# A change to a kernel

A Trainium2 kernel in Tile. Each change is traced through the code before it is run; then its result is given, and at the end why.

## The inputs

From the reference program:

~~~python
D_MODEL = 1024
BATCH = 1
SEQ = 1024
DEPTH = 2
N_MIXERS = 2
N_A_LAYERS = (DEPTH + 1) // 2
N_B_LAYERS = DEPTH // 2
DN_HEADS = 8
DN_HEAD_DIM = 128
DN_KEY = DN_HEADS * DN_HEAD_DIM
DN_VAL = DN_HEADS * DN_HEAD_DIM
DN_QKV = 2 * DN_KEY + DN_VAL
DN_IN = DN_QKV + DN_VAL + 2 * DN_HEADS
DN_CONV = 4
DN_CHUNK = 64
CF_CH = D_MODEL
CF_KERNEL = 31
FF_DIM = 4 * D_MODEL
ALPHA = (2.0 * DEPTH) ** 0.25
BETA_INIT = (8.0 * DEPTH) ** -0.25
N_MOD = 6
LN_EPS = 1e-5
RMS_EPS = 1e-6
L2_EPS = 1e-6
kernel_name = "hybrid_gdn_conformer_deepnorm_adaln"
_drawn_inputs = setup_inputs
def setup_inputs(seed: int = 0) -> dict:
    key = jax.random.key(seed)
    ks = jax.random.split(key, 24)
    nrm = jax.random.normal
    f32 = jnp.float32
    x = nrm(ks[0], (BATCH, SEQ, D_MODEL), f32)
    c = nrm(ks[1], (BATCH, D_MODEL), f32)
    ada_w = nrm(ks[2], (DEPTH, D_MODEL, N_MOD * D_MODEL), f32) * (0.1 * D_MODEL ** -0.5)
    ada_b = nrm(ks[3], (DEPTH, N_MOD * D_MODEL), f32) * 0.01
    ln_g = 1.0 + 0.01 * nrm(ks[4], (DEPTH, 2, D_MODEL), f32)
    ln_b = 0.01 * nrm(ks[5], (DEPTH, 2, D_MODEL), f32)
    dn_w_in = nrm(ks[6], (N_A_LAYERS, D_MODEL, DN_IN), f32) * D_MODEL ** -0.5
    dn_conv_w = nrm(ks[7], (N_A_LAYERS, DN_CONV, DN_QKV), f32) * DN_CONV ** -0.5
    dn_a_log = jnp.log(jax.random.uniform(ks[8], (N_A_LAYERS, DN_HEADS), f32, 1.0, 16.0))
    dt = jnp.exp(jax.random.uniform(ks[9], (N_A_LAYERS, DN_HEADS), f32, float(np.log(1e-3)), float(np.log(1e-1))))
    dn_dt_bias = dt + jnp.log(-jnp.expm1(-dt))
    dn_norm_w = 1.0 + 0.01 * nrm(ks[10], (N_A_LAYERS, DN_HEAD_DIM), f32)
    dn_w_out = nrm(ks[11], (N_A_LAYERS, DN_VAL, D_MODEL), f32) * (BETA_INIT * DN_VAL ** -0.5)
    cf_w_in = nrm(ks[12], (N_B_LAYERS, D_MODEL, 2 * CF_CH), f32) * D_MODEL ** -0.5
    cf_dw_w = nrm(ks[13], (N_B_LAYERS, CF_KERNEL, CF_CH), f32) * CF_KERNEL ** -0.5
    cf_dw_b = 0.01 * nrm(ks[14], (N_B_LAYERS, CF_CH), f32)
    cf_ln_g = 1.0 + 0.01 * nrm(ks[15], (N_B_LAYERS, CF_CH), f32)
    cf_ln_b = 0.01 * nrm(ks[16], (N_B_LAYERS, CF_CH), f32)
    cf_w_out = nrm(ks[17], (N_B_LAYERS, CF_CH, D_MODEL), f32) * (BETA_INIT * CF_CH ** -0.5)
    ff_w1 = nrm(ks[18], (DEPTH, D_MODEL, FF_DIM), f32) * D_MODEL ** -0.5
    ff_w2 = nrm(ks[19], (DEPTH, FF_DIM, D_MODEL), f32) * (BETA_INIT * FF_DIM ** -0.5)
    return {"x": x, "c": c, "ada_w": ada_w, "ada_b": ada_b, "ln_g": ln_g, "ln_b": ln_b,
            "dn_w_in": dn_w_in, "dn_conv_w": dn_conv_w, "dn_a_log": dn_a_log,
            "dn_dt_bias": dn_dt_bias, "dn_norm_w": dn_norm_w, "dn_w_out": dn_w_out,
            "cf_w_in": cf_w_in, "cf_dw_w": cf_dw_w, "cf_dw_b": cf_dw_b, "cf_ln_g": cf_ln_g,
            "cf_ln_b": cf_ln_b, "cf_w_out": cf_w_out, "ff_w1": ff_w1, "ff_w2": ff_w2}
def setup_inputs(seed=0):
    import zlib
    import numpy as np
    out = dict(_drawn_inputs(seed))
    spreads = {}
    factors = {'ada_b': 4.273,
     'ln_g': 2.77,
     'dn_norm_w': 36.327,
     'cf_dw_b': 8.0,
     'cf_ln_g': 64.0,
     'cf_ln_b': 64.0,
     'ln_b': 6.63}
    for name, (base, spread) in spreads.items():
        noise = np.random.default_rng([zlib.crc32(name.encode()), seed]).standard_normal(out[name].shape)
        drawn = base * np.exp(spread * noise) if base else spread * noise
        out[name] = __import__('jax').numpy.asarray(drawn.astype(out[name].dtype))
    for name, factor in factors.items():
        out[name] = (out[name] * factor).astype(out[name].dtype)
    return out
~~~

## The kernel

This version passes the check below.

~~~python
from contextlib import ExitStack
import numpy as np
import concourse.bass as bass
import concourse.tile as tile
from concourse import mybir
from concourse._compat import with_exitstack
F32 = mybir.dt.float32
F32R = mybir.dt.float32r
AF = mybir.ActivationFunctionType
ALU = mybir.AluOpType
PSUM = bass.MemoryType.PSUM
DRAM = bass.MemoryType.DRAM
P = 128
D = 1024
S = 1024
KT = D // P
HALF = 512
NH = 8
NCH = S // P
NC2 = NCH // 2
CONV = 4
CFK = 31
FF = 4096
ALPHA = 4.0 ** 0.25
LN_EPS = 1e-5
RMS_EPS = 1e-6
L2_EPS = 1e-6
NB = 16
SKEW0 = 4
SKEW1 = 5
C_ADAB = 0
C_LNG = C_ADAB + 96
C_LNB = C_LNG + 32
C_CONV = C_LNB + 32
C_NORM = C_CONV + 96
C_DW = C_NORM + 1
C_DWB = C_DW + 8 * CFK
C_CG = C_DWB + 8
C_CB = C_CG + 8
NCOLS = C_CB + 8
K_ID = 0
K_TRI = 1
K_STR = 2
K_LOW = 3
NCONST = 4
CONSTW = NCONST * P + NB * NB + 8
_mark = lambda s: None
@with_exitstack
def tile_hybrid(ctx, tc, xT, c, adaT, cols, rows, gates, w_gate, w_dn, w_dno, w_cf, w_cfo,
                w_1, w_2, consts, out):
    nc = tc.nc
    ve, sc, te, gp = nc.vector, nc.scalar, nc.tensor, nc.gpsimd
    uid = [0]
    def nm(s):
        uid[0] += 1
        return f"{s}_{uid[0]}"
    class Bufs:
        def __init__(self, name, **tags):
            self.stack = ExitStack()
            self.pool, self.tags = self.stack.enter_context(tc.tile_pool(name=name, bufs=1)), tags
        def __call__(self, tag, n=HALF, dt=F32, p=P):
            return self.pool.tile([p, n] if isinstance(n, int) else [p] + n, dt, name=nm(tag), tag=tag,
                                  bufs=self.tags.get(tag, 1))
        def close(self):
            self.stack.close()
    cb = Bufs("const")
    hb = Bufs("act", tz=3, lo=20)
    wb = Bufs("weights", raw=3, whi=2, wlo=2)
    sm = Bufs("small", st=2, mv=2, rs=2, nb=2, ssn=2, nk=2, br2=6, eq=6, gl=6, ss=3, Rt=2, vt=2)
    dr = ctx.enter_context(tc.tile_pool(name="dr", bufs=1, space=DRAM))
    pstack = ExitStack()
    banks = {}
    def psum_phase(**tags):
        pstack.close()
        banks["pool"] = pstack.enter_context(tc.tile_pool(name=nm("psum"), bufs=1, space=PSUM))
        banks.update(tags)
    def bank(tag):
        return banks["pool"].tile([P, HALF], F32, name=nm(tag), tag=tag, bufs=banks[tag])
    psum_phase(pd=2, pp=2, pi0=1, pi1=1, ps=2)
    def blk(j):
        return slice(j * P, (j + 1) * P)
    def half_of(hf):
        return slice(hf * HALF, (hf + 1) * HALF)
    mod = [[cb(f"mod{l}_{j}", KT) for j in range(6)] for l in range(2)]
    condb = cb("condb", D)
    def raw_tile(ap):
        raw = wb("raw", 1024)
        nc.sync.dma_start(raw, ap)
        return raw
    def ada(l, j, k):
        raw = raw_tile(adaT[l, j * KT + k])
        ve.tensor_tensor_reduce(out=raw, in0=raw, in1=condb, op0=ALU.mult, op1=ALU.add,
                                scale=1.0, scalar=0.0, accum_out=mod[l][j][:, k:k + 1])
        a = C_ADAB + l * 48 + j * KT + k
        m = mod[l][j][:, k:k + 1]
        ve.scalar_tensor_tensor(m, m, 1.0 if j in (1, 2, 4, 5) else 0.0, col[:, a:a + 1], op0=ALU.add, op1=ALU.add)
    ada_left = [(0, j, k) for j in (2, 3, 4, 5) for k in range(KT)] + [(1, j, k) for j in range(6) for k in range(KT)]
    def ada_some(n):
        for _ in range(min(n, len(ada_left))):
            ada(*ada_left.pop(0))
    def load_w(ap):
        raw = raw_tile(ap)
        hi = wb("whi", 1024, F32R)
        sc.copy(hi, raw)
        lo = wb("wlo", 1024, F32R)
        ve.tensor_tensor(lo, raw, hi.bitcast(F32), op=ALU.subtract)
        return hi, lo
    def mm3(ps, w, off, acts):
        n = len(acts)
        for i, (ah, al) in enumerate(acts):
            s_ = slice(off + i * P, off + (i + 1) * P)
            te.matmul(ps, lhsT=w[0][:, s_], rhs=ah, start=(i == 0), stop=False)
            te.matmul(ps, lhsT=w[0][:, s_], rhs=al, start=False, stop=False)
            te.matmul(ps, lhsT=w[1][:, s_], rhs=ah, start=False, stop=(i == n - 1))
    H = [[None] * KT, [None] * KT]
    AX = [[None] * KT, [None] * KT]
    def ax_tile(k, hf):
        return hb(f"ax{k}_{hf}")
    def lo_of(lo, x32, hi):
        ve.tensor_tensor(lo, x32, hi.bitcast(F32), op=ALU.subtract)
    def put_h(k, hf, hi_op, x32):
        hi, lo = hb(f"hh{k}_{hf}", dt=F32R), hb("lo", dt=F32R)
        hi_op(hi)
        lo_of(lo, x32, hi)
        H[hf][k] = (hi, lo)
    def power(o, i, e):
        gp.tensor_tensor(o, i, expo[e][:, 0:i.shape[1]], op=ALU.pow)
    def resid(ps, k, hf, g):
        ve.scalar_tensor_tensor(AX[hf][k], ps, g[:, k:k + 1], AX[hf][k], op0=ALU.mult, op1=ALU.add)
    _mark('ada0')
    nc.sync.dma_start(condb, c.broadcast_to([P, D]))
    sc.activation(condb, condb, AF.Silu)
    col = cb("col", NCOLS)
    nc.sync.dma_start(col, cols)
    def h0(k, hf):
        t = hb("tz")
        nc.sync.dma_start(t, xT[k][:, half_of(hf)])
        s_, b_ = mod[0][1][:, k:k + 1], mod[0][0][:, k:k + 1]
        x32 = hb("tz")
        sc.activation(x32, t, AF.Identity, bias=b_, scale=s_)
        put_h(k, hf, lambda hi: sc.activation(hi, t, AF.Identity, bias=b_, scale=s_), x32)
    for k in range(KT):
        ada(0, 0, k)
        ada(0, 1, k)
        h0(k, 0)
    kcl = cb("kcl", CONSTW)
    nc.sync.dma_start(kcl, consts)
    kc = kcl[:, 0:NCONST * P].rearrange("p (n m) -> p n m", m=P)
    low16 = kc[:, K_LOW, :]
    eye = kcl[:, NCONST * P:NCONST * P + NB * NB]
    blk_mask = kcl[:, NCONST * P + NB * NB:]
    gate_c = cb("gate_c", [2, NH])
    nc.sync.dma_start(gate_c, gates.rearrange("(o a) h -> o a h", o=1).broadcast_to([P, 2, NH]))
    ident = kc[:, K_ID, :]
    ones = cb("ones", 1)
    gp.memset(ones, 1.0)
    expo = {}
    for e in (0.5, -0.5):
        expo[e] = cb(nm("expo"), NC2)
        gp.memset(expo[e], e)
    dp = Bufs("dnp")
    db = Bufs("dn", pre=2, k=4, q=4, v=2, NT=2, VT=2, W=2, A=2, X=2, T=1, Xc=2)
    VC = [P, NC2, P]
    GS = [P, NH, NC2]
    nea = dp("nea", NH)
    sc.activation(nea, gate_c[:, 0, :], AF.Exp)
    ve.tensor_scalar(nea, nea, -1.0, None, op0=ALU.mult)
    hist = dp("hist", [24, CONV - 1])
    gp.memset(hist, 0.0)
    states = [dp(f"S{h}", P) for h in range(NH)]
    beta, gam, negam, kdec, gdr = {}, {}, {}, {}, {}
    def v3(t):
        return t.rearrange("p (c m) -> p c m", m=P)
    def bc_col(t2d):
        return t2d.unsqueeze(2).broadcast_to(VC)
    def flat(t):
        return t.rearrange("p h c -> p (h c)")
    def token_gates(hf):
        gw = load_w(w_gate)
        ps = bank("pd")
        mm3(ps, gw, 0, H[hf])
        gt = hb("tz")
        sc.copy(gt[0:16, :], ps[0:16, :])
        gps = bank("pp")
        for j in range(NC2):
            te.transpose(gps[:, j * 16:(j + 1) * 16], gt[0:16, blk(j)], ident[0:16, 0:16])
        gv = gps[:, 0:64].rearrange("p (c t h) -> p t h c", t=2, h=NH)
        def tile_(name):
            return dp(f"{name}{hf}", [NH, NC2])
        b_, gx, gy, gz, gq, gcol = [tile_(n) for n in ("beta", "gx", "gy", "gz", "gq", "gcol")]
        sc.activation(b_, gv[:, 0], AF.Sigmoid)
        ve.tensor_tensor(gx, gv[:, 1], gate_c[:, 1, :].unsqueeze(2).broadcast_to(GS), op=ALU.add)
        ve.tensor_scalar(gy, gx, -1.0, None, op0=ALU.mult)
        ve.tensor_tensor(gy, gx, gy, op=ALU.min)
        sc.activation(gy, gy, AF.Exp)
        ve.tensor_scalar(gz, gy, 2.0, None, op0=ALU.add)
        ve.reciprocal(gz, gz)
        ve.tensor_mul(gy, gy, gz)
        ve.tensor_mul(gz, gy, gy)
        ve.tensor_scalar(gq, gz, 2.0 / 19.0, 2.0 / 17.0, op0=ALU.mult, op1=ALU.add)
        for t_ in range(15, 0, -2):
            ve.tensor_mul(gq, gq, gz)
            ve.tensor_scalar(gq, gq, 2.0 / t_, None, op0=ALU.add)
        ve.tensor_mul(gq, gq, gy)
        ve.scalar_tensor_tensor(gq, gx, 0.0, gq, op0=ALU.max, op1=ALU.add)
        ve.tensor_tensor(gcol, gq, nea.unsqueeze(2).broadcast_to(GS), op=ALU.mult)
        n = NH * NC2
        ps = bank("pp")
        te.matmul(ps[:, 0:n], lhsT=kc[:, K_TRI, :], rhs=flat(gcol), start=True, stop=True)
        te.matmul(ps[:, n:2 * n], lhsT=kc[:, K_STR, :], rhs=flat(gcol), start=True, stop=True)
        gm, ng, kd = [tile_(x) for x in ("gam", "negam", "kdec")]
        ve.tensor_copy(flat(gm), ps[:, 0:n])
        sc.activation(flat(kd), ps[:, n:2 * n], AF.Exp)
        sc.activation(ng, gm, AF.Exp)
        ve.tensor_scalar(ng, ng, -1.0, None, op0=ALU.mult)
        ps = bank("pp")
        te.transpose(ps[0:n, 0:P], flat(gm), ident)
        grow = dp("grow", P, p=n)
        ve.tensor_copy(grow, ps[0:n, 0:P])
        d = dr.tile([NH, HALF], F32, name=nm("gdr"))
        nc.sync.dma_start(d.rearrange("h (c p) -> (h c) p", p=P), grow)
        beta[hf], gam[hf], negam[hf], kdec[hf], gdr[hf] = b_, gm, ng, kd, d
    def conv_tile(nt, hf, tag):
        w = load_w(w_dn[nt])
        ada_some(1)
        ps = bank("pd")
        mm3(ps, w, 0, H[hf])
        pre = db("pre", HALF + CONV - 1)
        gp.tensor_copy(pre[:, 0:CONV - 1], hist[:, nt, :])
        sc.copy(pre[:, CONV - 1:], ps)
        if hf == 0:
            gp.tensor_copy(hist[:, nt, :], pre[:, HALF:])
        a = db(tag)
        b_ = C_CONV + nt * CONV
        sc.activation(a, ps, AF.Copy, scale=col[:, b_ + 3:b_ + 4])
        for j in range(3):
            ve.scalar_tensor_tensor(a, pre[:, j:j + HALF], col[:, b_ + j:b_ + j + 1], a,
                                    op0=ALU.mult, op1=ALU.add)
        sc.activation(a, a, AF.Silu)
        return a
    def head_prep(h, hf, k, q, v):
        ps = bank("pp")
        for i, t in enumerate((k, q)):
            sq = db("sq")
            sc.activation(sq, t, AF.Square)
            for j in range(NC2):
                te.matmul(ps[:, i * NC2 + j:i * NC2 + j + 1], lhsT=sq[:, blk(j)], rhs=ones, start=True, stop=True)
        ssn = sm("ssn", [2, NC2])
        ve.tensor_scalar(flat(ssn), ps[:, 0:2 * NC2], L2_EPS, None, op0=ALU.add)
        nk = sm("nk", NC2)
        power(nk, ssn[:, 0, :], 0.5)
        br2 = sm("br2", NC2)
        ve.reciprocal(br2, ssn[:, 0, :])
        ve.tensor_mul(br2, br2, beta[hf][:, h, :])
        eq = sm("eq", NC2)
        ve.tensor_scalar(eq, ssn[:, 1, :], RMS_EPS * P, None, op0=ALU.mult)
        gb = db("gb")
        nc.sync.dma_start(gb, gdr[hf][h:h + 1, :].broadcast_to([P, HALF]))
        E = hb(f"ax{h % 3}_{1 - hf}")
        ve.tensor_tensor(v3(E), v3(gb), bc_col(gam[hf][:, h, :]), op=ALU.subtract)
        gp.affine_select(v3(E), v3(E), pattern=[[0, NC2], [1, P]], compare_op=ALU.is_ge, fill=-1.0e30,
                         base=0, channel_multiplier=-1)
        sc.activation(E, E, AF.Exp)
        sc.activation(gb, gb, AF.Exp)
        gl = sm("gl", NC2)
        gp.tensor_copy(gl, v3(gb)[:, :, P - 1])
        NT = db("NT")
        g = bank("pp")
        for j in range(NC2):
            te.matmul(g[:, blk(j)], lhsT=k[:, blk(j)], rhs=k[:, blk(j)], start=True, stop=True)
        for j in range(NC2):
            ve.scalar_tensor_tensor(NT[:, blk(j)], g[:, blk(j)], br2[:, j:j + 1], E[:, blk(j)],
                                    op0=ALU.mult, op1=ALU.mult)
        g = bank("pp")
        for j in range(NC2):
            te.matmul(g[:, blk(j)], lhsT=k[:, blk(j)], rhs=q[:, blk(j)], start=True, stop=True)
        ve.tensor_tensor(E, g, E, op=ALU.mult)
        ve.tensor_tensor(q, q, gb, op=ALU.mult)
        kd, vn = hb(f"ax{6 + h % 2}_{1 - hf}"), hb("lo")
        ps = bank("pp")
        for j in range(NC2):
            te.transpose(ps[:, blk(j)], k[:, blk(j)], ident)
        ve.tensor_tensor(v3(kd), v3(ps), bc_col(kdec[hf][:, h, :]), op=ALU.mult)
        ps = bank("pp")
        for j in range(NC2):
            te.transpose(ps[:, blk(j)], v[:, blk(j)], ident)
        ve.tensor_tensor(v3(vn), v3(ps), bc_col(nk), op=ALU.mult)
        return br2, eq, gl, E, kd, vn, NT
    def head_inv(h, hf, NT):
        pi = f"pi{h % 2}"
        d_in = dr.tile([P, HALF], F32, name=nm("d_in"), tag="d_in", bufs=2)
        nc.sync.dma_start(d_in, NT)
        A, X, T = db("A", [NB, NB], p=32), db("X", [NB, NB], p=32), db("T", [NB, NB], p=32)
        for ch in range(NC2):
            diag = bass.AP(d_in.tensor, d_in.offset + ch * P, [[NB * HALF + NB, 8], [HALF, NB], [1, NB]])
            nc.sync.dma_start(A[ch * 8:(ch + 1) * 8], diag)
        gp.tensor_copy(X, eye[0:32].rearrange("p (a b) -> p a b", a=NB))
        for i in range(NB - 1):
            sh = [32, i + 1, NB - 1 - i]
            t = T[:, 0:i + 1, i + 1:]
            ve.tensor_tensor(t, X[:, 0:i + 1, i:i + 1].broadcast_to(sh), A[:, i:i + 1, i + 1:].broadcast_to(sh),
                             op=ALU.mult)
            ve.tensor_tensor(X[:, 0:i + 1, i + 1:], X[:, 0:i + 1, i + 1:], t, op=ALU.subtract)
        d_out = dr.tile([32, NB * NB], F32, name=nm("d_out"), tag="d_out", bufs=2)
        nc.sync.dma_start(d_out, X.rearrange("p a b -> p (a b)"))
        Xc = db("Xc", [NC2, NB])
        nc.sync.dma_start(Xc, bass.AP(d_out.tensor, d_out.offset, [[NB, P], [8 * NB * NB, NC2], [1, NB]]))
        V, VT, W = hb(f"ax{3 + h % 3}_{1 - hf}"), db("VT"), db("W")
        sh = [P, NC2, 8, NB]
        ve.tensor_tensor(V.rearrange("p (c j b) -> p c j b", c=NC2, j=8), Xc.unsqueeze(2).broadcast_to(sh),
                         blk_mask.unsqueeze(1).unsqueeze(3).broadcast_to(sh), op=ALU.mult)
        def transposed(n):
            ps = bank(pi)
            for j in range(NC2):
                te.transpose(ps[0:n, j * n:(j + 1) * n], V[0:n, j * P:j * P + n], ident[0:n, 0:n])
            sc.copy(VT[0:n].rearrange("p (c m) -> p c m", c=NC2)[:, :, 0:n],
                    ps[0:n, 0:NC2 * n].rearrange("p (c m) -> p c m", c=NC2))
        def at(t, j, r, c, n):
            return t[r:r + n, j * P + c:j * P + c + n]
        transposed(P)
        ps = bank(pi)
        for j in range(NC2):
            te.matmul(ps[:, blk(j)], lhsT=NT[:, blk(j)], rhs=VT[:, blk(j)], start=True, stop=True)
        ve.tensor_tensor(v3(W), v3(ps), low16.unsqueeze(1).broadcast_to(VC), op=ALU.mult)
        ps = bank(pi)
        for j in range(NC2):
            te.matmul(ps[:, blk(j)], lhsT=W[:, blk(j)], rhs=V[:, blk(j)], start=True, stop=True)
        ve.tensor_tensor(V, V, ps, op=ALU.subtract)
        for b_, n in ((32, P), (64, 64)):
            transposed(n)
            w = bank(pi)
            for j in range(NC2):
                for r in range(0, P, 2 * b_):
                    te.matmul(at(w, j, r + b_, r, b_), lhsT=at(NT, j, r, r + b_, b_), rhs=at(VT, j, r, r, b_),
                              start=True, stop=True)
            for r in range(0, P, 2 * b_):
                sc.copy(v3(W)[r + b_:r + 2 * b_, :, r:r + b_], v3(w)[r + b_:r + 2 * b_, :, r:r + b_])
            x = bank(pi)
            for j in range(NC2):
                for r in range(0, P, 2 * b_):
                    te.matmul(at(x, j, r, r + b_, b_), lhsT=at(W, j, r + b_, r, b_), rhs=at(V, j, r + b_, r + b_, b_),
                              start=True, stop=True)
            for r in range(0, P, 2 * b_):
                sc.activation(v3(V)[r:r + b_, :, r + b_:r + 2 * b_], v3(x)[r:r + b_, :, r + b_:r + 2 * b_], AF.Copy,
                              scale=-1.0)
        return V
    def head_scan(h, hf, k, q, V, br2, eq, gl, E, kd, vn):
        o_tok = db("o")
        ss = sm("ss", NC2)
        St = states[h]
        for j in range(NC2):
            ch = hf * NC2 + j
            cs = blk(j)
            if ch == 0:
                Rt = vn[:, cs]
            else:
                pp = bank("ps")
                te.matmul(pp[:, 0:P], lhsT=k[:, cs], rhs=St, start=True, stop=True)
                Rt = sm("Rt", P)
                ve.scalar_tensor_tensor(Rt, pp[:, 0:P], negam[hf][:, h, j:j + 1], vn[:, cs], op0=ALU.mult, op1=ALU.add)
            pu = bank("ps")
            te.matmul(pu[:, 0:P], lhsT=V[:, cs], rhs=Rt, start=True, stop=True)
            vt = sm("vt", P)
            ve.tensor_scalar(vt, pu[:, 0:P], br2[:, j:j + 1], None, op0=ALU.mult)
            po = bank("ps")
            if ch:
                te.matmul(po[:, 0:P], lhsT=q[:, cs], rhs=St, start=True, stop=False)
            te.matmul(po[:, 0:P], lhsT=E[:, cs], rhs=vt, start=(ch == 0), stop=True)
            if ch < NCH - 1:
                pS = bank("ps")
                te.matmul(pS[:, 0:P], lhsT=kd[:, cs], rhs=vt, start=True, stop=True)
                if ch == 0:
                    ve.tensor_copy(St, pS[:, 0:P])
                else:
                    ve.scalar_tensor_tensor(St, St, gl[:, j:j + 1], pS[:, 0:P], op0=ALU.mult, op1=ALU.add)
            sc.copy(o_tok[:, cs], po[:, 0:P])
            sc.activation(po[:, 0:P], po[:, 0:P], AF.Square, accum_out=ss[:, j:j + 1])
        ve.scalar_tensor_tensor(ss, ss, 1.0 / P, eq, op0=ALU.mult, op1=ALU.add)
        power(ss, ss, -0.5)
        ve.tensor_tensor(v3(o_tok), v3(o_tok), bc_col(ss), op=ALU.mult)
        ps = bank("ps")
        for j in range(NC2):
            te.transpose(ps[:, blk(j)], o_tok[:, blk(j)], ident)
        AX[hf][h] = ax_tile(h, hf)
        sc.copy(AX[hf][h], ps)
    def head(h, hf):
        _mark(f'proj{hf}{h}')
        k, q, v = conv_tile(8 + h, hf, "k"), conv_tile(h, hf, "q"), conv_tile(16 + h, hf, "v")
        _mark(f'prep{hf}{h}')
        br2, eq, gl, E, kd, vn, NT = head_prep(h, hf, k, q, v)
        _mark(f'inv{hf}{h}')
        V = head_inv(h, hf, NT)
        _mark(f'scan{hf}{h}')
        head_scan(h, hf, k, q, V, br2, eq, gl, E, kd, vn)
    def out_gate(hf):
        for h in range(NH):
            w = load_w(w_dn[24 + h])
            ps = bank("pd")
            mm3(ps, w, 0, H[hf])
            z = hb("tz")
            sc.activation(z, ps, AF.Silu)
            ve.scalar_tensor_tensor(AX[hf][h], z, col[:, C_NORM:C_NORM + 1], AX[hf][h], op0=ALU.mult, op1=ALU.mult)
        for h in range(NH):
            put_h(h, hf, lambda hi: sc.copy(hi, AX[hf][h]), AX[hf][h])
    for hf in range(2):
        _mark(f'gates{hf}')
        token_gates(hf)
        for h in range(NH):
            head(h, hf)
            if hf == 0:
                _mark('h0B')
                h0(h, 1)
        _mark(f'z{hf}')
        out_gate(hf)
    db.close()
    dp.close()
    psum_phase(pd=4, pp=2, ps=2)
    lb = Bufs("ln", tl=2)
    def ln_tok(r, tt):
        st = sm("st", [2, 6])
        pss = []
        for g in range(2):
            ps = bank("pp")
            for j in range(4):
                te.transpose(ps[:, blk(j)], r[g * 4 + j][:, blk(tt)], ident)
            ve.bn_stats(st[:, g, :], ps)
            pss.append(ps)
        mv = sm("mv", 2)
        ve.bn_aggr(mv, st)
        rs = sm("rs", 1)
        gp.tensor_scalar(rs, mv[:, 1:2], LN_EPS, None, op0=ALU.add)
        power(rs, rs, -0.5)
        nb = sm("nb", 1)
        ve.scalar_tensor_tensor(nb, mv[:, 0:1], -1.0, rs, op0=ALU.mult, op1=ALU.mult)
        xn = [hb("lo"), hb("lo")]
        for g in range(2):
            sc.activation(xn[g], pss[g], AF.Identity, bias=nb, scale=rs)
        return xn
    def ln_back(r, evac):
        xs = [ln_tok(r, tt) for tt in range(4)]
        for k in range(KT):
            ps = bank("ps")
            for tt in range(4):
                te.transpose(ps[:, blk(tt)], xs[tt][k // 4][:, blk(k % 4)], ident)
            evac(k, ps)
    def mod_cols(l, which):
        a = (l * 2 + which) * KT
        g, b = col[:, C_LNG + a:C_LNG + a + KT], col[:, C_LNB + a:C_LNB + a + KT]
        shift, scale = (mod[l][3], mod[l][4]) if which == 0 else (mod[l + 1][0], mod[l + 1][1])
        o = cb(f"lnc{l}_{which}", [4, KT])
        ve.tensor_mul(o[:, 0], g, scale)
        ve.tensor_mul(o[:, 1], b, scale)
        ve.tensor_add(o[:, 1], o[:, 1], shift)
        ve.tensor_scalar(o[:, 2], g, ALPHA, None, op0=ALU.mult)
        ve.tensor_scalar(o[:, 3], b, ALPHA, None, op0=ALU.mult)
        return o
    def ln_mod(hf, o):
        r = list(AX[hf])
        def evac(k, ps):
            sg, sb, ag, ab = [o[:, i, k:k + 1] for i in range(4)]
            h32 = lb("tl")
            ve.tensor_scalar(h32, ps, sg, sb, op0=ALU.mult, op1=ALU.add)
            put_h(k, hf, lambda hi: sc.activation(hi, ps, AF.Identity, bias=sb, scale=sg), h32)
            AX[hf][k] = ax_tile(k, hf)
            sc.activation(AX[hf][k], ps, AF.Identity, bias=ab, scale=ag)
        ln_back(r, evac)
    def out_proj(w_dram, g, hf):
        for k in range(KT):
            w = load_w(w_dram[k])
            ps = bank("pd")
            mm3(ps, w, 0, H[hf])
            resid(ps, k, hf, g)
    def mlp_up(mb, l, ci, halves):
        _mark(f'm{l}_up{halves}')
        hid = {hf: [] for hf in halves}
        for f in range(4):
            w = load_w(w_1[l, ci * 4 + f])
            for hf in halves:
                ps = bank("pd")
                mm3(ps, w, 0, H[hf])
                r = hb("tz")
                sc.activation(r, ps, AF.Relu)
                s_ = mb("ts")
                ve.scalar_tensor_tensor(s_, ps, 0.0, r, op0=ALU.max, op1=ALU.mult)
                hi, lo = mb("xh", dt=F32R), mb("xl", dt=F32R)
                sc.copy(hi, s_)
                lo_of(lo, s_, hi)
                hid[hf].append((hi, lo))
        return hid
    def mlp_down(l, ci, hid):
        _mark(f'm{l}_dn{tuple(hid)}')
        for dp_ in range(KT // 2):
            w = load_w(w_2[l, ci, dp_])
            for j in range(2):
                for hf in hid:
                    ps = bank("pd")
                    mm3(ps, w, j * 512, hid[hf])
                    resid(ps, dp_ * 2 + j, hf, mod[l][5])
    def mlp(mb, l, ci, *halves):
        mlp_down(l, ci, mlp_up(mb, l, ci, halves))
    _mark('dno0')
    o00 = mod_cols(0, 0)
    for hf in range(2):
        for k in range(KT):
            AX[hf][k] = ax_tile(k, hf)
            nc.sync.dma_start(AX[hf][k], xT[k][:, half_of(hf)])
            gp.tensor_scalar(AX[hf][k], AX[hf][k], ALPHA, None, op0=ALU.mult)
        _mark(f'dno{hf}')
        out_proj(w_dno, mod[0][2], hf)
        _mark(f'ln00_{hf}')
        ln_mod(hf, o00)
    mb = Bufs("mlp0", xh=8, xl=8, ts=2)
    mlp(mb, 0, 0, 0)
    mlp(mb, 0, 0, 1)
    for ci in range(1, SKEW0):
        mlp(mb, 0, ci, 0, 1)
        _mark('ada1')
        ada_some(100 if ci == SKEW0 - 1 else 16)
    o01, o10 = mod_cols(0, 1), mod_cols(1, 0)
    mb.close()
    mb = Bufs("cf", xh=4, xl=4, ts=2, cv=10, u=5)
    CV = [[None] * KT, [None] * KT]
    chist = cb("chist", [KT, CFK - 1])
    gp.memset(chist, 0.0)
    def cf_in(hf, ct):
        _mark(f'cfin{hf}')
        wv, wg = load_w(w_cf[ct]), load_w(w_cf[KT + ct])
        pv, pg = bank("pd"), bank("pd")
        mm3(pv, wv, 0, H[hf])
        mm3(pg, wg, 0, H[hf])
        sg = hb("tz")
        sc.activation(sg, pg, AF.Sigmoid)
        u = mb("u", HALF + CFK - 1)
        gp.tensor_copy(u[:, 0:CFK - 1], chist[:, ct, :])
        ve.tensor_tensor(u[:, CFK - 1:], pv, sg, op=ALU.mult)
        if hf == 0:
            gp.tensor_copy(chist[:, ct, :], u[:, HALF:])
        _mark(f'conv{hf}')
        at = tc.cur_priority
        tc.cur_priority = at + 4000
        cv = mb("cv")
        b_ = C_DW + ct * CFK
        sc.activation(cv, u[:, CFK - 1:], AF.Identity, bias=col[:, C_DWB + ct:C_DWB + ct + 1],
                      scale=col[:, b_ + CFK - 1:b_ + CFK])
        for j in range(CFK - 1):
            ve.scalar_tensor_tensor(cv, u[:, j:j + HALF], col[:, b_ + j:b_ + j + 1], cv, op0=ALU.mult, op1=ALU.add)
        tc.cur_priority = at
        CV[hf][ct] = cv
    def ln_silu(hf):
        def evac(k, ps):
            s_ = lb("tl")
            sc.activation(s_, ps, AF.Silu, bias=col[:, C_CB + k:C_CB + k + 1], scale=col[:, C_CG + k:C_CG + k + 1])
            put_h(k, hf, lambda hi: sc.copy(hi, s_), s_)
        ln_back(CV[hf], evac)
    def cf_out(hf):
        _mark(f'lncf{hf}')
        ln_silu(hf)
        _mark(f'cfo{hf}')
        out_proj(w_cfo, mod[1][2], hf)
        _mark(f'ln10_{hf}')
        ln_mod(hf, o10)
    def ln01(hf):
        _mark(f'ln01_{hf}')
        ln_mod(hf, o01)
    def pieces(l, ci, hf):
        h_ = {}
        def up():
            h_.update(mlp_up(mb, l, ci, (hf,)))
        return [up, lambda: mlp_down(l, ci, h_)]
    for ci in range(SKEW0, 8):
        mlp(mb, 0, ci, 0)
    ln01(0)
    fill = [p_ for ci in range(SKEW0, 8) for p_ in pieces(0, ci, 1)]
    for p_ in fill[:2]:
        p_()
    fill = fill[2:]
    for ct in range(KT):
        cf_in(0, ct)
        if fill:
            fill.pop(0)()
            if not fill:
                ln01(1)
    fill = [p_ for ci in range(SKEW1) for p_ in pieces(1, ci, 0)]
    for ct in range(3):
        cf_in(1, ct)
    cf_out(0)
    for ct in range(3, 5):
        cf_in(1, ct)
    for ct in range(5, KT):
        fill.pop(0)()
        cf_in(1, ct)
    for p_ in fill[:-2]:
        p_()
    cf_out(1)
    for p_ in fill[-2:]:
        p_()
    for ci in range(SKEW1):
        mlp(mb, 1, ci, 1)
    mb.close()
    mb = Bufs("mlp1", xh=8, xl=8, ts=2)
    for ci in range(SKEW1, 7):
        mlp(mb, 1, ci, 0, 1)
    mlp(mb, 1, 7, 0)
    h7 = mlp_up(mb, 1, 7, (1,))
    mlp_down(1, 7, h7)
    mb.close()
    mb = Bufs("fin")
    rw = [[mb(f"rw{i}{g}") for g in range(2)] for i in range(2)]
    for i in range(2):
        for g in range(2):
            nc.sync.dma_start(rw[i][g], rows[i:i + 1, half_of(g)].broadcast_to([P, HALF]))
    for hf in range(2):
        _mark(f'fin{hf}')
        for tt in range(4):
            xn = ln_tok(AX[hf], tt)
            t0 = (hf * 4 + tt) * P
            for g in range(2):
                ve.tensor_mul(xn[g], xn[g], rw[0][g])
                gp.tensor_tensor(xn[g], xn[g], rw[1][g], op=ALU.add)
                nc.sync.dma_start(out[t0:t0 + P, half_of(g)], xn[g])
    mb.close()
    lb.close()
    pstack.close()
    for b in (sm, wb, hb, cb):
        b.close()
def _wtiles(w):
    k, n = w.shape
    return np.ascontiguousarray(w.reshape(k // P, P, n // P, P).transpose(2, 1, 0, 3)).reshape(n // P, P, k)
def _cols(v):
    return v.reshape(-1, P).T
def _consts():
    i = np.arange(P)
    r, c_ = i[:, None], i[None, :]
    m = [r == c_, r <= c_, r > c_, ((r // NB) % 2 == 1) & (c_ // NB == r // NB - 1),
         np.broadcast_to(np.eye(NB).reshape(1, -1), (P, NB * NB)), r // NB == np.arange(8)[None, :]]
    return np.concatenate([a.astype(np.float32) for a in m], axis=1)
def layout(x, c, ada_w, ada_b, ln_g, ln_b, dn_w_in, dn_conv_w, dn_a_log, dn_dt_bias,
           dn_norm_w, dn_w_out, cf_w_in, cf_dw_w, cf_dw_b, cf_ln_g, cf_ln_b, cf_w_out, ff_w1, ff_w2):
    cols = np.concatenate([
        _cols(ada_b), _cols(ln_g), _cols(ln_b),
        dn_conv_w[0].reshape(CONV, 24, P).transpose(2, 1, 0).reshape(P, 96),
        dn_norm_w[0][:, None],
        cf_dw_w[0].reshape(CFK, KT, P).transpose(2, 1, 0).reshape(P, KT * CFK),
        _cols(cf_dw_b), _cols(cf_ln_g), _cols(cf_ln_b)], axis=1)
    wg = np.zeros((D, P), np.float32)
    wg[:, :16] = dn_w_in[0][:, 4096:4112]
    return {
        "xT": x[0].T.reshape(KT, P, S),
        "c": c,
        "adaT": ada_w.transpose(0, 2, 1).reshape(2, 48, P, D),
        "cols": cols,
        "rows": np.stack([ln_g[1, 1], ln_b[1, 1]]),
        "gates": np.stack([dn_a_log[0], dn_dt_bias[0]]),
        "w_gate": _wtiles(wg)[0],
        "w_dn": _wtiles(dn_w_in[0][:, :4096]),
        "w_dno": _wtiles(dn_w_out[0]),
        "w_cf": _wtiles(cf_w_in[0]),
        "w_cfo": _wtiles(cf_w_out[0]),
        "w_1": np.stack([_wtiles(w) for w in ff_w1]),
        "w_2": ff_w2.reshape(2, 8, 4, P, 4, 2, P).transpose(0, 1, 4, 3, 5, 2, 6).reshape(2, 8, 4, P, 1024),
        "consts": _consts(),
    }
def kernel(**inputs):
    import concourse.bacc as _bacc
    import concourse.tile as _tile
    from concourse.bass_utils import run_bass_kernel_spmd as _run
    nc = _bacc.Bacc("TRN2", target_bir_lowering=False, num_devices=1)
    arrays, args = {}, []
    for name, a in layout(**{k: np.asarray(v) for k, v in inputs.items()}).items():
        a = np.ascontiguousarray(a)
        arrays[f"in_{name}_dram"] = a
        args.append(nc.dram_tensor(f"in_{name}_dram", a.shape, mybir.dt.from_np(a.dtype), kind="ExternalInput").ap())
    args.append(nc.dram_tensor("out_0_dram", (S, D), F32, kind="ExternalOutput").ap())
    with _tile.TileContext(nc) as tc:
        tile_hybrid(tc, *args)
    r = _run(nc, [arrays], core_ids=[0])
    return r.results[0]["out_0_dram"].reshape(1, S, D)
~~~

## The check

Each version is built for the chip and then run in the instruction-level simulator with its race detector on. The run must end, and the outputs must be finite and agree with the reference within bounds. A version can fail by a data race, a semaphore race, a deadlock, NaN or inf, wrong values, a read of memory that it has not written, or a refusal by the build. The simulator fills memory that was never written with NaN and refuses most reads of bytes that still belong to an earlier tile. Tile gives a tile its slot at its first write; tiles of one tag take their slots in the order in which the code first writes them, while other ready work may be reordered; a deadlock over slots is found when the kernel is built. The race detector takes semaphore waits and drains, with what follows from them, as order. Queue order serves between TensorE's matmuls and transposes, except in the row-tile case below; on another engine it does not order a compute instruction's write after an earlier compute instruction's read, whatever the distance. It also counts as data races, when nothing orders them, two engines on one PSUM bank and 32-partition quadrant, reads included; two matmuls from different row tiles of one tiling mode into one bank and quadrant; and two Pool instructions in which different Q7 cores both read or both write the same 16 partitions, the cores being counted from each operand's start partition. A wait on an engine's compute instruction covers its earlier compute instructions. Most reads of SBUF or PSUM bytes last written under another tensor's name are refused, padding included.

## Change 1, to the kernel above

~~~diff
--- before.py
+++ after.py
@@ -26,7 +26,7 @@
 RMS_EPS = 1e-6
 L2_EPS = 1e-6
 NB = 16
-SKEW0 = 4
+SKEW0 = 3
 SKEW1 = 5
 C_ADAB = 0
 C_LNG = C_ADAB + 96
@@ -46,7 +46,7 @@
 CONSTW = NCONST * P + NB * NB + 8
 _mark = lambda s: None
 @with_exitstack
-def tile_hybrid(ctx, tc, xT, c, adaT, cols, rows, gates, w_gate, w_dn, w_dno, w_cf, w_cfo,
+def tile_hybrid(ctx, tc, xT, c, adaT, cols, rows, gates, w_gate, w_first, w_dn, w_dno, w_cf, w_cfo,
                 w_1, w_2, consts, out):
     nc = tc.nc
     ve, sc, te, gp = nc.vector, nc.scalar, nc.tensor, nc.gpsimd
@@ -94,7 +94,8 @@
         a = C_ADAB + l * 48 + j * KT + k
         m = mod[l][j][:, k:k + 1]
         ve.scalar_tensor_tensor(m, m, 1.0 if j in (1, 2, 4, 5) else 0.0, col[:, a:a + 1], op0=ALU.add, op1=ALU.add)
-    ada_left = [(0, j, k) for j in (2, 3, 4, 5) for k in range(KT)] + [(1, j, k) for j in range(6) for k in range(KT)]
+    ada_left = [(l, j, k) for l, j in ((0, 2), (0, 3), (0, 4), (0, 5), (1, 0), (1, 1), (1, 2), (1, 3), (1, 4), (1, 5))
+                for k in range(KT)]
     def ada_some(n):
         for _ in range(min(n, len(ada_left))):
             ada(*ada_left.pop(0))
@@ -105,13 +106,13 @@
         lo = wb("wlo", 1024, F32R)
         ve.tensor_tensor(lo, raw, hi.bitcast(F32), op=ALU.subtract)
         return hi, lo
-    def mm3(ps, w, off, acts):
+    def mm3(ps, w, off, acts, first=True, last=True):
         n = len(acts)
         for i, (ah, al) in enumerate(acts):
             s_ = slice(off + i * P, off + (i + 1) * P)
-            te.matmul(ps, lhsT=w[0][:, s_], rhs=ah, start=(i == 0), stop=False)
+            te.matmul(ps, lhsT=w[0][:, s_], rhs=ah, start=(first and i == 0), stop=False)
             te.matmul(ps, lhsT=w[0][:, s_], rhs=al, start=False, stop=False)
-            te.matmul(ps, lhsT=w[1][:, s_], rhs=ah, start=False, stop=(i == n - 1))
+            te.matmul(ps, lhsT=w[1][:, s_], rhs=ah, start=False, stop=(last and i == n - 1))
     H = [[None] * KT, [None] * KT]
     AX = [[None] * KT, [None] * KT]
     def ax_tile(k, hf):
@@ -139,10 +140,14 @@
         x32 = hb("tz")
         sc.activation(x32, t, AF.Identity, bias=b_, scale=s_)
         put_h(k, hf, lambda hi: sc.activation(hi, t, AF.Identity, bias=b_, scale=s_), x32)
+    first = [bank(t) for t in ("pd", "pd", "pp", "pp", "pi0", "pi1", "ps")]
     for k in range(KT):
         ada(0, 0, k)
         ada(0, 1, k)
         h0(k, 0)
+        w = load_w(w_first[k])
+        for n, ps in enumerate(first):
+            mm3(ps, w, n * P, [H[0][k]], k == 0, k == KT - 1)
     kcl = cb("kcl", CONSTW)
     nc.sync.dma_start(kcl, consts)
     kc = kcl[:, 0:NCONST * P].rearrange("p (n m) -> p n m", m=P)
@@ -176,9 +181,12 @@
     def flat(t):
         return t.rearrange("p h c -> p (h c)")
     def token_gates(hf):
-        gw = load_w(w_gate)
-        ps = bank("pd")
-        mm3(ps, gw, 0, H[hf])
+        if hf == 0:
+            ps = first[0]
+        else:
+            gw = load_w(w_gate)
+            ps = bank("pd")
+            mm3(ps, gw, 0, H[hf])
         gt = hb("tz")
         sc.copy(gt[0:16, :], ps[0:16, :])
         gps = bank("pp")
@@ -221,10 +229,15 @@
         nc.sync.dma_start(d.rearrange("h (c p) -> (h c) p", p=P), grow)
         beta[hf], gam[hf], negam[hf], kdec[hf], gdr[hf] = b_, gm, ng, kd, d
     def conv_tile(nt, hf, tag):
-        w = load_w(w_dn[nt])
-        ada_some(1)
-        ps = bank("pd")
-        mm3(ps, w, 0, H[hf])
+        i = 1 + 3 * (nt % 8) + (1, 0, 2)[nt // 8]
+        if hf == 0 and i < len(first):
+            ps = first[i]
+        else:
+            w = load_w(w_dn[nt])
+            if nt % 2:
+                ada_some(1)
+            ps = bank("pd")
+            mm3(ps, w, 0, H[hf])
         pre = db("pre", HALF + CONV - 1)
         gp.tensor_copy(pre[:, 0:CONV - 1], hist[:, nt, :])
         sc.copy(pre[:, CONV - 1:], ps)
@@ -416,7 +429,7 @@
     dp.close()
     psum_phase(pd=4, pp=2, ps=2)
     lb = Bufs("ln", tl=2)
-    def ln_tok(r, tt):
+    def ln_stats(r, tt):
         st = sm("st", [2, 6])
         pss = []
         for g in range(2):
@@ -432,6 +445,9 @@
         power(rs, rs, -0.5)
         nb = sm("nb", 1)
         ve.scalar_tensor_tensor(nb, mv[:, 0:1], -1.0, rs, op0=ALU.mult, op1=ALU.mult)
+        return mv, rs, nb, pss
+    def ln_tok(r, tt):
+        _, rs, nb, pss = ln_stats(r, tt)
         xn = [hb("lo"), hb("lo")]
         for g in range(2):
             sc.activation(xn[g], pss[g], AF.Identity, bias=nb, scale=rs)
@@ -515,8 +531,7 @@
     for ci in range(1, SKEW0):
         mlp(mb, 0, ci, 0, 1)
         _mark('ada1')
-        ada_some(100 if ci == SKEW0 - 1 else 16)
-    o01, o10 = mod_cols(0, 1), mod_cols(1, 0)
+        ada_some(16)
     mb.close()
     mb = Bufs("cf", xh=4, xl=4, ts=2, cv=10, u=5)
     CV = [[None] * KT, [None] * KT]
@@ -547,14 +562,13 @@
         tc.cur_priority = at
         CV[hf][ct] = cv
     def ln_silu(hf):
+        _mark(f'lncf{hf}')
         def evac(k, ps):
             s_ = lb("tl")
             sc.activation(s_, ps, AF.Silu, bias=col[:, C_CB + k:C_CB + k + 1], scale=col[:, C_CG + k:C_CG + k + 1])
             put_h(k, hf, lambda hi: sc.copy(hi, s_), s_)
         ln_back(CV[hf], evac)
     def cf_out(hf):
-        _mark(f'lncf{hf}')
-        ln_silu(hf)
         _mark(f'cfo{hf}')
         out_proj(w_cfo, mod[1][2], hf)
         _mark(f'ln10_{hf}')
@@ -569,31 +583,40 @@
         return [up, lambda: mlp_down(l, ci, h_)]
     for ci in range(SKEW0, 8):
         mlp(mb, 0, ci, 0)
+        _mark('ada1')
+        ada_some(8 if ci < 7 else 100)
+    o01, o10 = mod_cols(0, 1), mod_cols(1, 0)
     ln01(0)
     fill = [p_ for ci in range(SKEW0, 8) for p_ in pieces(0, ci, 1)]
     for p_ in fill[:2]:
         p_()
     fill = fill[2:]
-    for ct in range(KT):
+    for ct in range(6):
         cf_in(0, ct)
-        if fill:
-            fill.pop(0)()
-            if not fill:
-                ln01(1)
+        fill.pop(0)()
+    while fill:
+        fill.pop(0)()
+    ln01(1)
+    cf_in(0, 6)
+    cf_in(0, 7)
+    cf_in(1, 0)
+    ln_silu(0)
+    cf_in(1, 1)
+    cf_in(1, 2)
+    cf_out(0)
+    cf_in(1, 3)
+    cf_in(1, 4)
     fill = [p_ for ci in range(SKEW1) for p_ in pieces(1, ci, 0)]
-    for ct in range(3):
-        cf_in(1, ct)
-    cf_out(0)
-    for ct in range(3, 5):
-        cf_in(1, ct)
     for ct in range(5, KT):
         fill.pop(0)()
         cf_in(1, ct)
-    for p_ in fill[:-2]:
-        p_()
+    while len(fill) > 3:
+        fill.pop(0)()
+    ln_silu(1)
+    fill.pop(0)()
     cf_out(1)
-    for p_ in fill[-2:]:
-        p_()
+    fill.pop(0)()
+    fill.pop(0)()
     for ci in range(SKEW1):
         mlp(mb, 1, ci, 1)
     mb.close()
@@ -601,23 +624,38 @@
     for ci in range(SKEW1, 7):
         mlp(mb, 1, ci, 0, 1)
     mlp(mb, 1, 7, 0)
-    h7 = mlp_up(mb, 1, 7, (1,))
-    mlp_down(1, 7, h7)
-    mb.close()
-    mb = Bufs("fin")
     rw = [[mb(f"rw{i}{g}") for g in range(2)] for i in range(2)]
     for i in range(2):
         for g in range(2):
             nc.sync.dma_start(rw[i][g], rows[i:i + 1, half_of(g)].broadcast_to([P, HALF]))
-    for hf in range(2):
+    def ln_last(hf, tt):
         _mark(f'fin{hf}')
-        for tt in range(4):
-            xn = ln_tok(AX[hf], tt)
-            t0 = (hf * 4 + tt) * P
-            for g in range(2):
-                ve.tensor_mul(xn[g], xn[g], rw[0][g])
-                gp.tensor_tensor(xn[g], xn[g], rw[1][g], op=ALU.add)
-                nc.sync.dma_start(out[t0:t0 + P, half_of(g)], xn[g])
+        mv, rs, nb, pss = ln_stats(AX[hf], tt)
+        t0 = (hf * 4 + tt) * P
+        xn = [hb("lo"), hb("lo")]
+        ve.scalar_tensor_tensor(xn[0], pss[0], mv[:, 0:1], rw[0][0], op0=ALU.subtract, op1=ALU.mult)
+        sc.activation(xn[1], pss[1], AF.Identity, bias=nb, scale=rs)
+        ve.scalar_tensor_tensor(xn[0], xn[0], rs, rw[1][0], op0=ALU.mult, op1=ALU.add)
+        gp.tensor_tensor(xn[1], xn[1], rw[0][1], op=ALU.mult)
+        gp.tensor_tensor(xn[1], xn[1], rw[1][1], op=ALU.add)
+        for g in range(2):
+            nc.sync.dma_start(out[t0:t0 + P, half_of(g)], xn[g])
+    hid = mlp_up(mb, 1, 7, (1,))
+    for tt in range(4):
+        ln_last(0, tt)
+    for q in range(2):
+        qs = slice(q * 256, (q + 1) * 256)
+        _mark('m1_last')
+        for dp_ in range(KT // 2):
+            w = load_w(w_2[1, 7, dp_])
+            for j in range(2):
+                ps = bank("pd")
+                k = dp_ * 2 + j
+                mm3(ps[:, 0:256], w, j * 512, [(a[:, qs], b[:, qs]) for a, b in hid[1]])
+                ve.scalar_tensor_tensor(AX[1][k][:, qs], ps[:, 0:256], mod[1][5][:, k:k + 1], AX[1][k][:, qs],
+                                        op0=ALU.mult, op1=ALU.add)
+        for tt in range(2 * q, 2 * q + 2):
+            ln_last(1, tt)
     mb.close()
     lb.close()
     pstack.close()
@@ -652,6 +690,8 @@
         "rows": np.stack([ln_g[1, 1], ln_b[1, 1]]),
         "gates": np.stack([dn_a_log[0], dn_dt_bias[0]]),
         "w_gate": _wtiles(wg)[0],
+        "w_first": np.concatenate([wg] + [dn_w_in[0][:, n * P:(n + 1) * P] for n in (8, 0, 16, 9, 1, 17, 10)],
+                                  axis=1).reshape(KT, P, 1024),
         "w_dn": _wtiles(dn_w_in[0][:, :4096]),
         "w_dno": _wtiles(dn_w_out[0]),
         "w_cf": _wtiles(cf_w_in[0]),
~~~

### Trace

1. The hunks, in order.
- `SKEW0` goes from 4 to 3; it moves the layer-0 MLP loop bounds.
- New input `w_first`, shape [8, 128, 1024].
- `ada_left` is rewritten with the same 80 entries in the same order.
- `mm3` gains `first` and `last` for `start` and `stop`.
- The prologue takes seven PSUM tiles `first` (pd, pd, pp, pp, pi0, pi1, ps) and accumulates into all of them over k.
- `token_gates(0)` reads `first[0]`.
- `conv_tile` reads `first[i]` for early heads; `ada_some(1)` runs only for odd `nt` in the else branch.
- `ln_tok` is split into `ln_stats` and `ln_tok`.
- The `ada_some` counts change; `mod_cols(0, 1)` and `mod_cols(1, 0)` move later.
- `ln_silu` leaves `cf_out`; the conformer order changes (tags cv, u, xh, xl, lo).
- The final LN becomes `ln_last`; the last `mlp_down` is split into 256-column halves; `rw` moves to pool `mlp1`.
- `layout` builds `w_first`.

2. Is the mapping of `first` right? `i = 1 + 3 * (nt % 8) + (1, 0, 2)[nt // 8]`. nt=8 gives 1, nt=0 gives 2, nt=16 gives 3, nt=9 gives 4, nt=1 gives 5, nt=17 gives 6, nt=10 gives 7. The column blocks of `w_first` are `wg`, 8, 0, 16, 9, 1, 17, 10, so block n matches `first[n]`. nt=10 fails `i < len(first)` and loads `w_dn[10]`. The position of `w_first` in the dict, after `w_gate`, matches the signature.

3. Do the accumulation flags hold? `start=(first and i == 0)` with one-element `acts` is true only at k=0, and `stop` only at k=7. Each `first` tile is [128, 512] fp32, a whole bank. The Trainium skill page "PSUM — Partial Sum Buffer" states that a first matmul clears the written-bits of its own bank only, so the seven groups do not disturb each other.

4. PSUM slots. `psum_phase(pd=2, pp=2, pi0=1, pi1=1, ps=2)` gives eight banks. At k=0 the prologue writes all seven `first` tiles:
- pd holds `first[0]` and `first[1]` (2 of 2).
- pp holds `first[2]` and `first[3]` (2 of 2).
- pi0 and pi1 are full.
- ps holds `first[6]` (1 of 2).

A slot returns only after the last access of its tile.

5. Who needs pp next? In `token_gates(0)`: `gps = bank("pp")`, written by `te.transpose(gps[:, j * 16:(j + 1) * 16], ...)`. Both pp slots are taken, so `gps` needs `first[2]` or `first[3]` released. Their readers are in `conv_tile(0, 0, "q")` and `conv_tile(16, 0, "v")`: `sc.copy(pre[:, CONV - 1:], ps)` and `sc.activation(a, ps, AF.Copy, ...)`. These stand later in the code than the transposes.

6. Can those readers run ahead, or do they depend on `gps`? Their operands:
- `ps`, complete after the prologue at k=7.
- `pre = db("pre", ...)`, bufs 2. The order of first writes is k0, q0, v0, each first written by `gp.tensor_copy(pre[:, 0:CONV - 1], hist[:, nt, :])`, which needs only the `hist` memset.
- `a = db(tag)` with k=4, q=4, v=2, all empty.
- `col`, loaded before the loop.

k0 and q0 take the two `pre` slots. v0 needs the release of k0's `pre`, whose last readers are the three `scalar_tensor_tensor` taps, which need only `a` and `col`. Nothing here reads `gps`, `beta` or `gam`. Tile reorders ready work, and here the order rule binds only tiles of one tag. So `first[2]` is read and released, `gps` gets that slot, and no cycle forms.

7. The rest of pp. After `gps`, two more `bank("pp")` tiles follow in `token_gates`, then those of `head_prep`. Each needs a free slot in code order. `first[3]` frees as in step 6, and `gps` frees after `sc.activation(b_, gv[:, 0], ...)` and the `gx` add. The tag moves on.

8. pi0, pi1 and ps. `head_inv(0)` needs pi0, held by `first[4]`, which is read by `conv_tile(9, 0, "k")` of head 1. That needs a `pre` slot (order k0, q0, v0, k1) and the second k slot of 4; neither waits on head 0's prep. `first[5]` on pi1 is read by q1 before `head_inv(1)` in code. `first[6]` on ps is read by v1, which takes the second v slot of 2. `head_scan(0)` meanwhile has the other ps slot; `pp`, `pu`, `po` and `pS` can proceed once v1 frees the second. `po` and `pS` are live together only if both slots exist: `po` is released by `sc.copy` and the Square, independent of `pS`. No cycle.

9. Are the `mod` tiles written before their first read? Half 0 makes `ada_some(1)` calls in the else branch for heads 2 to 7 with odd `nt`. The parity of 8+h, h and 16+h equals that of h, so h=3, 5, 7 give 9 calls. Half 1 has h=1, 3, 5, 7, giving 12. The total is 21. The list runs (0,2) entries 1–8, (0,3) entries 9–16, (0,4) entries 17–24. After 21 pops, `mod[0][4]` columns 0–4 are written and columns 5–7 are not. The passing code popped 48 here.

10. The first reader. Right after the DeltaNet loop, `o00 = mod_cols(0, 0)` takes `shift, scale = (mod[l][3], mod[l][4])` and runs `ve.tensor_mul(o[:, 0], g, scale)` over all eight columns. `out_gate` has no `ada_some`. The next call, `ada_some(16)`, comes in the loop `for ci in range(1, SKEW0)`, later in the code. Columns 5–7 of `mod0_4` have no earlier writer, and their later writes are ordered after this read. The tile has its slot from column 0's write, so the read meets 12 bytes per partition that `mod0_4` never wrote. Pool `const` is the first pool opened and stays open, so no earlier tile owned those bytes. They hold the NaN fill unless the read is refused outright.

11. A second instance. `mlp(mb, 0, 0, 0)` calls `resid(..., mod[l][5])` with `mod[0][5]`, entries 25–32, wholly unwritten at that point: the read precedes the tile's first write in the code. It comes after step 10 in execution, since the MLP input depends on `o00`. What the builder does with a tile read before any write is not among the printed lines.

12. Remaining places. By `ci == 7`, `ada_some(100)` empties the list before `o01, o10`. `ln_last` computes (x − mean)·g·rs + b for g=0, with one PSUM input, which is legal. The Pool operations there use SBUF only. cv peaks at 9 tiles before `ln_silu(0)`, within 10. `fill` has 10 pieces: 2, then 6, then 2. The q-split reads token blocks 2q and 2q+1 after their columns are updated. `rw` adds 8 KiB to `mlp1`: 36+8 KiB against 42.6 KiB for `cf` (8+8+4+20+10.6 = 50.6 on recount), so it fits.

13. Weighing. The slot pressure of steps 4–8 resolves by reordering. The certain fault is step 10: `mod_cols(0, 0)` reads `mod[0][4]` columns 5–7 before any write, on every schedule, followed by `mod[0][5]`. The forecast is a refused read of unwritten memory; NaN spreading through `o00` is the second reading, and a build refusal over `mod0_5` the third.

Verdict before the run: it reads memory that it has not written, or goes out of bounds (chance of passing: 2 in 100).

### Result

The version read memory that it had not written, or went out of bounds.

~~~text
RuntimeError: Attempt to read data for sbuf tensor mod0_4_6_76 (id: 10) accessed memory that's partially uninitialized
~~~

## Trying a fix

Steps 9 and 10 found it: `mod0_4_6_76` is `mod[0][4]`, partially uninitialized because 21 pops leave columns 5–7 unwritten. Step 11's `mod[0][5]` shares the shortage. The DeltaNet loop must supply at least 32 pops; letting half 1 call `ada_some(1)` on every tile gives 9 + 24 = 33.

~~~diff
--- before.py
+++ after.py
@@ -235,5 +235,5 @@
         else:
             w = load_w(w_dn[nt])
-            if nt % 2:
+            if hf or nt % 2:
                 ada_some(1)
             ps = bank("pd")
~~~

With 33 pops, `mod[0][2]` to `mod[0][5]` are full before `mod_cols(0, 0)` and the first MLP. The remaining 47 drain as 16, 16, 8 and 7 before `o01`. Twelve more `raw` tiles come in half 1, each released by its own multiply, so no slot cycle is expected. No tile is added to any pool. The main risk is a race or value fault in the reordered conformer or `ln_last`, which the stopped run may not have reached. Chance of passing: 88 in 100.

The patched version passed the check.

The pass bears out the count of pops; the patched version was not run on a chip. It cures the fault by supplying the writes, and gives up the halved rate of `ada_some(1)` in half 1, while half 0 keeps it. "The DeltaNet loop must supply at least 32 pops" is too strong: 24 are due before `mod_cols(0, 0)`, the rest before the first `resid` with `mod[0][5]`, so calls after the loop would serve too.

## Why change 1 failed

The rule is program order: a tile's column must be written by an instruction that stands in the code before its first reader, since a write that comes later is ordered after the read. `ada_left` is filled in fixed order, so the number of pops decides which columns exist at a given line. In the earlier kernel the unconditional `ada_some(1)` ran once for each of 24 tiles in each half, 48 pops, which covered these lines.

By the code, a chip would be harmed too (not run): stale SBUF bytes would scale three of the eight feature blocks of the layer-0 MLP input.

The trace in hindsight. The trace's forecast was right, and steps 9 and 10 decided it.

Step 12 has two false details. "`ada_some(100)` empties the list": in the failing version 59 − 32 = 27 entries would be left after the 16s, and the calls of 8 use them up at `ci` = 6, so it pops nothing. "42.6 KiB for `cf`" is 50.6, as that step's own recount says.

Step 11 left the builder's handling of `mod0_5` open; the failing version built and ran as far as the refused read. That read was refused before NaN spread, which settles step 13's ranking. The patched version keeps the seven `first` banks and passes, so the slot cycle weighed in steps 4–8 does not form.

To carry over. When a change alters how often a deferred work list such as `ada_left` is popped, count the pops up to each first reader of the tiles that the list fills, and compare the count with the position of the last entry that the reader needs.
